# A change to a kernel

A Trainium2 kernel in raw Bass for eight cores. Each change is traced through the code before it is run; then its result is given, and at the end why.

## The inputs

From the reference program:

~~~python
D_MODEL = 1024
BATCH = 1
SEQ = 4096
DEPTH = 1
GRID_W = 64
CTX_LEN = 256
D_MIX = D_MODEL
D_A = D_MIX // 2
D_B = D_MIX - D_A
CHUNK = 128
SGU_GROUPS = 4
SGU_CH = D_A // SGU_GROUPS
NA_HEAD_DIM = 64
NA_HEADS = D_B // NA_HEAD_DIM
WIN_R = 8
WIN_C = 16
D_IN = 3 * D_A + 4 * D_B
BRANCH_WIDTHS = (D_A, D_A, D_A, D_B, D_B, D_B, D_B)
SPLIT_POINTS = tuple(int(s) for s in np.cumsum(BRANCH_WIDTHS)[:-1])
KV_START = 3 * D_A + D_B
KV_END = 3 * D_A + 3 * D_B
EPS = 1e-6
NEG_INF = -1e30
kernel_name = "hybrid_sgu_natten_prefix_block"
_drawn_inputs = setup_inputs
def setup_inputs(seed: int = 0) -> dict:
    key = jax.random.key(seed)
    ks = jax.random.split(key, 16)
    f32 = jnp.float32
    nrm = lambda k, shape: jax.random.normal(k, shape, dtype=f32)
    return {
        "x": nrm(ks[0], (BATCH, SEQ, D_MODEL)),
        "c": nrm(ks[1], (BATCH, D_MODEL)),
        "ctx": nrm(ks[2], (BATCH, CTX_LEN, D_MODEL)),
        "c_ctx": nrm(ks[3], (D_MODEL,)),
        "w_ada": nrm(ks[4], (DEPTH, D_MODEL, 3 * D_MODEL)) * (0.5 * D_MODEL ** -0.5),
        "b_ada": nrm(ks[5], (DEPTH, 3 * D_MODEL)) * 0.02,
        "norm_g": 1.0 + 0.02 * nrm(ks[6], (DEPTH, D_MODEL)),
        "w_in": nrm(ks[7], (DEPTH, D_MODEL, D_IN)) * D_MODEL ** -0.5,
        "sgu_norm_g": 1.0 + 0.02 * nrm(ks[8], (DEPTH, D_A)),
        "w_spatial": nrm(ks[9], (DEPTH, SGU_GROUPS, CHUNK, CHUNK)) * CHUNK ** -0.5,
        "b_spatial": nrm(ks[10], (DEPTH, SGU_GROUPS, CHUNK)) * 0.02,
        "q_norm_g": 1.0 + 0.02 * nrm(ks[11], (DEPTH, NA_HEAD_DIM)),
        "k_norm_g": 1.0 + 0.02 * nrm(ks[12], (DEPTH, NA_HEAD_DIM)),
        "rpb": nrm(ks[13], (DEPTH, NA_HEADS, 2 * WIN_R - 1, 2 * WIN_C - 1)) * 0.02,
        "w_out": nrm(ks[14], (DEPTH, D_MIX, D_MODEL)) * D_MIX ** -0.5,
    }
def setup_inputs(seed=0):
    import zlib
    import numpy as np
    out = dict(_drawn_inputs(seed))
    spreads = {}
    factors = {'ctx': 5.773,
     'b_ada': 6.379,
     'norm_g': 8.0,
     'sgu_norm_g': 8.0,
     'b_spatial': 8.0,
     'q_norm_g': 8.0,
     'k_norm_g': 8.0,
     'rpb': 8.0}
    for name, (base, spread) in spreads.items():
        noise = np.random.default_rng([zlib.crc32(name.encode()), seed]).standard_normal(out[name].shape)
        drawn = base * np.exp(spread * noise) if base else spread * noise
        out[name] = __import__('jax').numpy.asarray(drawn.astype(out[name].dtype))
    for name, factor in factors.items():
        out[name] = (out[name] * factor).astype(out[name].dtype)
    return out
~~~

## The kernel

This version passes the check below. Parts that the changes do not touch are left out, as marked.

~~~python
from contextlib import ExitStack
import numpy as np
import concourse.bass as bass
from concourse import mybir
F32 = mybir.dt.float32
F32R = mybir.dt.float32r
ACT = mybir.ActivationFunctionType
ALU = mybir.AluOpType
AX = mybir.AxisListType
CORES = 8
P = 128
D = 1024
KT = D // P
SEQ, CTX = 4096, 256
DA = 512
GROUPS = 4
H, DH = 8, 64
GW = 64
ROWS = SEQ // GW // CORES
OWN = ROWS * GW
OT = OWN // P
WR, WC = 8, 16
RPR, RPC = 2 * WR - 1, 2 * WC - 1
SLOTS = 2 * ROWS
LT = SLOTS * GW // P
TILES = LT + CTX // P
GR, HC = 4, 32
NG = OWN // P
# ... lines 29 to 37 stand in the diff
ITEMS = NG * H
EPS = 1e-6
MASKED = 1e30
HIGHEST = 3.0e38
FIRST = OT
LATE = FIRST - 1
RAW = 4
EARLY_SUMS = 2
RAMP = 6
BRING = 4
PAIRS = 8 // 2
PRING = 4
SRING = 4
# ... lines 51 to 54 left out
SLOT_OF = [GR + 2 * i for i in range(OT)] + [0, 2, GR + ROWS, GR + ROWS + 2]
B_MOD, QUADS = 4, 4
B_SUMS, B_FIRST = (0, 1, 2, 3), 3
# ... lines 58 to 62 left out
B_SCORE = (2, 0)
B_PT, B_O = 4, (6, 7)
B_OUT = (2, 3, 0, 1, 4, 5, 6, 7)
HALF = KT // 2
GROUPED = ((0,), (1,), (2, 3), (4, 5), (6, 7))
# ... lines 68 to 80 left out
def build_program(nc):
    def inp(name, shape):
        return nc.dram_tensor(name, shape, F32, kind="ExternalInput").ap()
# ... lines 84 to 90 left out
    w_d = inp("weights", [NW, P, DA])
    ws_d = inp("w_spatial_t", [P, GROUPS * P])
    bs_d = inp("b_spatial", [1, GROUPS * P])
    sgu_d = inp("sgu_norm_g", [1, DA])
    rpb_d = inp("rpb_rows", [NG // 2, H * TR * TW])
    mask_d = inp("mask", [NG, P, LAT])
    y_d = nc.dram_tensor("y", [D, OWN], F32, kind="ExternalOutput").ap()
    v_d = nc.dram_tensor("v_rows", [2, SLOTS, KC, DA], F32, kind="Internal").ap()
    table_d = nc.dram_tensor("bias_tables", [NG, HC, H * TR, KC], F32, kind="Internal").ap()
    es = ExitStack()
    def sb(name, shape, dt=F32, stack=es):
        return stack.enter_context(nc.sbuf_tensor(name, shape, dt))
    def overlay(name, *stages):
        made, most = [], 0
        for stage in stages:
            with ExitStack() as here:
                made.append([sb(n, s, dt, here) for n, s, dt in stage])
            most = max(most, sum(int(np.prod(s[1:])) for _, s, _ in stage))
        sb(name, [P, most])
        return made
    def sem(name):
        return es.enter_context(nc.semaphore(name))
    ident = sb("ident", [P, P])
# ... lines 114 to 121 left out
    h_sumsq, h_meansq, h_rstd = (sb(n, [P, 2, H]) for n in ("h_sumsq", "h_meansq", "h_rstd"))
    v_sumsq, v_meansq, v_rstd = (sb(n, [P, OT, GROUPS]) for n in ("v_sumsq", "v_meansq", "v_rstd"))
    least, den, rden_col = sb("least", [P, SRING]), sb("den", [P, 2, H]), sb("rden_col", [P, H])
    bias, mask = [sb(f"bias{i}", [P, KEYS]) for i in range(BRING)], [sb(f"mask{i}", [P, LAT]) for i in range(2)]
    w_a = sb("w_a", [P, KT, 2, DA], F32R)
    raw = [sb(f"w_raw{i}", [P, DA]) for i in range(RAW)]
    act_hi, act_lo = sb("act_hi", [P, KT, OWN], F32R), sb("act_lo", [P, KT, OWN], F32R)
    v_ctx = sb("v_ctx", [P, CTX // P, DA])
    (w_mod, x_T), (k_T,) = overlay(
        "at_keys", [("mod_blocks", [P, 3, KT, 2 * P], F32), ("x_T", [P, KT, FIRST * P], F32)],
# ... lines 132 to 148 stand in the diff
        [("x_cols", [P, KT, P], F32), ("hf0", [P, GROUPS * P], F32), ("hf1", [P, GROUPS * P], F32)]
        + [(n, [P, KT, P], F32R) for n in ("s_hi0", "s_hi1", "s_lo0", "s_lo1")]
        + [("v_sb0", [P, DA], F32), ("v_sb1", [P, DA], F32)],
        [("spread_pad", [P, OT * DA], F32), ("gate_cond", [P, D], F32), ("gate_tanh", [P, D], F32),
         ("branch_pad", [P, 2 * OWN], F32), ("w_gate0", [P, D], F32), ("w_gate1", [P, D], F32)],
        [("v_gate", [P, OT, DA], F32), ("mixed", [P, GROUPS, OWN], F32)]
        + [(f"branch{c}", [P, OWN], F32) for c in range(GROUPS)],
        [(f"v_win{i}", [P, DA], F32) for i in range(LC)]
        + [(f"v_win{LC + i}", [P, DA], F32) for i in range(LC)]
        + [("stream_pad", [P, GROUPS * OWN], F32), ("rden", [P, DA], F32)])
    x_cols, hf0, hf1, s_hi0, s_hi1, s_lo0, s_lo1, v_sb0, v_sb1 = streaming
    hf, s_hi, s_lo, v_sb = (hf0, hf1), (s_hi0, s_hi1), (s_lo0, s_lo1), (v_sb0, v_sb1)
    gate_cond, gate_tanh, w_gate = spreading[1], spreading[2], spreading[4:6]
    v_gate, mixed, branch = gating[0], gating[1], gating[2:]
    v_win, rden = (attending[:LC], attending[LC:2 * LC]), attending[-1]
# ... lines 164 to 171 stand in the diff
    gate_cond_in = sem("gate_cond_in")
    x_in = [sem(f"x_in{i}") for i in range(2)]
    x_first_in = [sem(f"x_first_in{i}") for i in range(KT // 2)]
    wmod_in = [sem(f"w_mod_in{i}") for i in range(3)]
    raw_in = [sem(f"w_raw_in{i}") for i in range(RAW)]
    wgate_in = [sem(f"w_gate_in{i}") for i in range(2)]
    v_out = [sem(f"v_out{i}") for i in range(2)]
    table_out = sem("table_out")
    vwin_in = [[sem(f"v_win_in{i}_{j}") for j in range(LC)] for i in range(2)]
    bias_in = [sem(f"bias_in{i}") for i in range(BRING)]
# ... lines 182 to 185 left out
        sem(n) for n in ("consts_ready", "cond_tanhed", "cond_cleared", "cond_made", "picked", "pick_made"))
    mods_summed, mods_taken, mods_turned, cols_made = (
        sem(n) for n in ("mods_summed", "mods_taken", "mods_turned", "cols_made"))
# ... lines 189 to 192 left out
        sem(n) for n in ("ones_ready", "first_squared", "first_added", "first_summed", "first_meaned", "first_rooted"))
# ... lines 194 to 200 left out
    gb_done, gb_tanhed, gb_silued = sem("gb_done"), sem("gb_tanhed"), sem("gb_silued")
    va_done, va_gelued, va_squared, va_meaned, va_rooted, va_normed = (
        sem(f"va_{n}") for n in ("done", "gelued", "squared", "meaned", "rooted", "normed"))
    mix_done, mix_biased = sem("mix_done"), sem("mix_biased")
    ua_done, ua_gelued = sem("ua_done"), sem("ua_gelued")
    branch_used = sem("branch_used")
    ga_done, ga_tanhed, ga_silued, outa_made, outa_rounded, outa_split = (
# ... lines 208 to 214 stand in the diff
    recip_made, recip_ready, recip_turned, gate_scaled, outb_made, outb_rounded, outb_split, outb_split_pool = (
        sem("recip_made"), sem("recip_ready"), sem("recip_turned"), sem("gate_scaled"), sem("outb_made"), sem("outb_rounded"),
        sem("outb_split"), sem("outb_split_pool"))
    product, result_ready = sem("product"), sem("result_ready")
    def w_slot(n):
        if n < NKV:
            return (w_b if n % 2 else w_a)[:, n // 2]
# ... lines 222 to 230 left out
    def group_of(j):
        return next(i for i, group in enumerate(GROUPED) if j in group)
    def mod_places(j):
        at = 4 * GROUPED[group_of(j)].index(j)
        return banks[:, B_MOD, at:at + 2], banks[:, B_MOD, at + 2:at + 4]
    late_loads = {BRING + 2 + k: NIN + HALF + k for k in range(HALF)} | {2 * H + 4 + k: NIN + KT + k for k in range(RAW)}
    def h_seq(t, half):
        return KT + 2 * (t - FIRST) + half
    def h_parts(t, half):
        ks = slice(4 * half, 4 * half + 4)
        return s_hi[t % 2][:, ks], s_lo[t % 2][:, ks]
    def three_products(bank, left, right, first, last):
# ... lines 243 to 248 stand in the diff
        return banks[:, turn_bank(t)].rearrange("p (h c) -> p h c", h=H // 2), hi, lo
    def query_piece(t, row):
        groups, at = slice(t // 2 * 2, t // 2 * 2 + 2), slice(2 * (t % 2) + row, P, GR)
        src = banks[:, TOK_BANKS[t]].rearrange("p (h r b c) -> p h r b c", h=H // 2, r=2, b=2)[:, :, row]
        return src, *(q[:, part, :, groups, at] for part in range(2))
    def group_tokens(ap, g):
        rg, half = divmod(g, 2)
        rows = ap[:, :, rg * GR * GW:(rg + 1) * GR * GW].rearrange("p a (r c) -> p a r c", c=GW)
        return rows[:, :, :, half * HC:(half + 1) * HC]
    with es, nc.Block() as block:
        @block.sync
        def _(sp):
            def load_x(t):
                if t >= FIRST + 2:
                    sp.wait_ge(x_squared, t - FIRST - 1)
                sp.dma_start(x_place(t)[:], x_d[t]).then_inc(x_arrived(t)[0], 16)
            def load_first(i):
                sp.dma_start(x_T[:, 2 * i:2 * i + 2].rearrange("p k c -> p (k c)"), x_first_d[i]
                             ).then_inc(x_first_in[i], 16)
            def load_columns(t):
                if t > FIRST:
                    sp.wait_ge(h_made, h_seq(t, 0))
                sp.dma_start(x_cols[:], x_cols_d[t - FIRST]).then_inc(columns_in, 16)
            def load_mod(j):
                if j >= 3:
                    sp.wait_ge(mods_summed, group_of(j - 3) + 1)
                sp.dma_start(w_mod[:, j % 3].rearrange("p k c -> p (k c)"), wmod_d[j]).then_inc(wmod_in[j % 3], 16)
            def load_w(n):
                if n >= RAW:
                    sp.wait_ge(*split_count(n - RAW))
                sp.dma_start(raw[n % RAW][:], w_d[n]).then_inc(raw_in[n % RAW], 16)
            def store_v(t):
                sp.wait_ge(v_copied, t + 1)
                for half in range(2):
                    for r in range(2):
                        at = r * GW + half * TPAD
                        sp.dma_start(v_d[half, SLOT_OF[t] + r], v_sb[t % 2][at:at + KC, :]).then_inc(v_out[t % 2], 16)
            for i in range(2):
                load_first(i)
            sp.dma_start(cols[:], cols_d).then_inc(cols_in, 16)
# ... lines 289 to 310 left out
            for t in range(LATE, TILES):
# ... lines 312 to 317 left out
                if t - LATE < NG:
                    g = t - LATE
                    at = g // 2 * (H * TR * TW) + TPAD + WC - 1 - g % 2 * (WC // 2)
                    sp.dma_start(table_d[g].rearrange("q n c -> n q c"),
                                 bass.AP(rpb_d.tensor, at, [[TW, H * TR], [-1, HC], [1, KC]])).then_inc(table_out, 16)
            sp.wait_ge(x_squared, TILES - FIRST)
            sp.dma_start(ws_T[:].rearrange("p g c -> p (g c)"), ws_d).then_inc(spatial_in, 16)
            sp.dma_start(bs_bc[:].rearrange("p g c -> p (g c)"), bs_d.to_broadcast([P, GROUPS * P])
                         ).then_inc(spatial_in, 16)
            sp.dma_start(sgu_bc[:], sgu_d.to_broadcast([P, DA])).then_inc(spatial_in, 16)
            for n in range(NKV, NKV + KT):
                load_w(n)
            sp.wait_ge(v_done, TILES)
            sp.dma_start(gate_cond[:], cond_d.to_broadcast([P, D])).then_inc(gate_cond_in, 16)
            for b in range(2):
                sp.wait_ge(v_out[b], V_STORES * 16 * LT // 2)
            def load_gate(k):
                if k >= 2:
                    sp.wait_ge(gate_used, k - 1)
                sp.dma_start(w_gate[k % 2][:], wgate_d[k]).then_inc(wgate_in[k % 2], 16)
            def load_values(g, j):
                if g == 0 and j == 0:
                    sp.wait_ge(mix_done, OT)
                elif g == 1 and j == 0:
                    sp.wait_ge(outa_made, GROUPS)
# ... lines 343 to 358 stand in the diff
                    sp.wait_ge(bias_ready, H * (g - 1))
                sp.dma_start(mask[g % 2][:], mask_d[g]).then_inc(mask_in[g % 2], 16)
            load_gate(0)
            load_gate(1)
            gate_after = {NKV + KT + RAW: 2, NKV + KT + RAW + 1: 3, POOL_SPLITS[0]: 4, POOL_SPLITS[1]: 5,
                          POOL_SPLITS[KT - 1] + 1 + RAW: 6, POOL_SPLITS[KT - 1] + 2 + RAW: 7}
            first_u, first_ga = NKV + 3 * KT, NKV + 4 * KT
            for n in range(NKV + KT, NIN):
# ... lines 367 to 369 left out
                if n == first_u:
                    sp.wait_ge(table_out, 16 * NG)
                    load_mask(0)
                    load_bias(0)
                if first_u + 1 <= n < first_u + BRING:
                    load_bias(n - first_u)
                if n == first_u + BRING + 2:
                    load_mask(1)
                if n >= NIN - LC:
                    load_values(0, n - NIN + LC)
            for n in range(NIN, NIN + BRING):
                load_w(n)
            for t in range(BRING, ITEMS):
                g, h = divmod(t, H)
# ... lines 384 to 386 left out
                if g and h < LC:
                    load_values(g, h)
                if h == 2 and 1 < g + 1 < NG:
                    load_mask(g + 1)
            sp.wait_ge(scored, ITEMS // 2)
            for i in range(KT // 2):
                sp.dma_start(x_res[:, 2 * i:2 * i + 2].rearrange("p k c -> p (k c)"), x_first_d[i]).then_inc(xres_in, 16)
            for n in range(NIN + KT + RAW, NW):
                load_w(n)
            for n in range(KT):
                sp.wait_ge(result_ready, n + 1)
                sp.dma_start(y_d[n * P:(n + 1) * P, :], result[n % 4][:]).then_inc(y_out[n % 4], 16)
            for b in range(4):
                sp.wait_ge(y_out[b], 16 * KT // 4)
        @block.gpsimd
        def _(pool):
            nc.gpsimd.memset(ident[:], 0.0).then_inc(ident_cleared, 1)
            nc.gpsimd.memset(minus_half[:], -0.5).then_inc(half_ready, 1)
            pool.wait_ge(ident_cleared, 1)
            nc.gpsimd.affine_select(out=ident[:], in_=ident[:], compare_op=ALU.not_equal, fill=1.0, base=0,
                                    pattern=[[-1, P]], channel_multiplier=1).then_inc(ident_ready, 1)
            nc.gpsimd.memset(cond_st[:], 0.0).then_inc(cond_cleared, 1)
# ... lines 409 to 415 stand in the diff
                                        ALU.pow).then_inc(x_rooted, 1)
            def root_heads(i):
                pool.wait_ge(meaned, i + 1)
                if i >= 2:
                    pool.wait_ge(qk_normed, i - 1)
                nc.gpsimd.tensor_tensor(h_rstd[:, i % 2], h_meansq[:, i % 2], minus_half[:, 0:H], ALU.pow).then_inc(rooted, 1)
# ... lines 422 to 440 left out
                split_w(n)
            for t in range(OT):
                pool.wait_ge(va_meaned, t + 1)
                nc.gpsimd.tensor_tensor(v_rstd[:, t], v_meansq[:, t], minus_half[:, 0:GROUPS],
                                        ALU.pow).then_inc(va_rooted, 1)
            def mask_bias(t):
# ... lines 447 to 453 stand in the diff
                pool.wait_ge(branch_used, GROUPS)
                nc.gpsimd.tensor_tensor(branch[c][:], branch[c][:], mixed[:, c, :], ALU.mult
                                        ).then_inc(outa_made, 1)
            for t in range(BRING):
                mask_bias(t)
            mix_gate(0)
            mask_bias(BRING)
            mask_bias(BRING + 1)
            for c in range(1, GROUPS):
                mix_gate(c)
                mask_bias(BRING + 1 + c)
# ... lines 465 to 473 left out
            for t in range(BRING + 1 + GROUPS, ITEMS):
                mask_bias(t)
                if t >= 2 * H and t % H == 0:
                    split_outputs(t // H - 2)
                k, odd = divmod(t - RAMP - BRING, 2)
# ... lines 479 to 482 left out
            split_outputs(NG - 2)
        @block.tensor
        def _(pe):
            def spread_rstd(t):
# ... lines 487 to 489 left out
                nc.tensor.transpose(banks[:, B_RSTD, 0:P], x_rstd[:, t:t + 1].to_broadcast([P, P]), ident[:]
                                    ).then_inc(rstd_spread, 1)
            def tile_product(t, bank, weights, k):
                rows = slice(t * P, (t + 1) * P) if t < OT else slice(0, P)
                left = ((act_hi, act_lo) if t < OT else (s_hi[t % 2], s_lo[t % 2]))
                return three_products(banks[:, bank], [a[:, k, rows] for a in left],
                                      [weights[:, k, 0, :], weights[:, k, 1, :]], k == 0, k == KT - 1)
            def turn_heads(i, bank):
                pe.wait_ge(qk_normed, i + 1)
                for k in range(H // 2):
                    at = slice(k * P, (k + 1) * P)
                    last = nc.tensor.transpose(banks[:, bank, at], qkn[i % 2][:, at], ident[:])
# ... lines 502 to 512 left out
            def warm(count):
                for _ in range(count):
                    nc.tensor.matmul(banks[:, FIRST_K[0], 0:P], ident[:], ident[:], start=True, stop=True)
            warm(WARM_UP)
            pe.wait_ge(first_added, KT - 1)
            for t in range(FIRST):
                last = nc.tensor.matmul(banks[:, B_SUMS[t], 0:2], squares_T[:, 0, t * P:(t + 1) * P], ones[:],
                                        start=True, stop=True)
            last.then_inc(first_summed, 1)
            def sum_mods(i):
# ... lines 523 to 529 left out
                places = sorted(j % 3 for j in group)
                slots = slice(places[0], places[-1] + 1, max(places[-1] - places[0], 1))
                for k in range(KT):
                    rows = slice(k % QUADS * (P // QUADS), (k % QUADS + 1) * (P // QUADS))
                    last = nc.tensor.matmul(banks[rows, B_MOD, 0:2 * P * len(group)], cond_st[:, k, :],
                                            w_mod[:, slots, k, :], start=(k < QUADS), stop=(k >= KT - QUADS))
                last.then_inc(mods_summed, 1)
            def turn_mods(i):
# ... lines 538 to 540 left out
                places = sorted(j % 3 for j in GROUPED[i])
                for j in GROUPED[i]:
                    for s in range(2):
                        at = (2 * places.index(j % 3) + s) * P
                        last = nc.tensor.matmul(mod_places(j)[s], mod_part[i % 2][:, at:at + P], pick[:],
# ... lines 546 to 549 left out
            for t in range(FIRST):
                last = nc.tensor.transpose(banks[:, B_FIRST, t * P:(t + 1) * P],
                                           x_rstd[:, t:t + 1].to_broadcast([P, P]), ident[:])
# ... lines 553 to 555 left out
            for j in range(KT):
                pe.wait_ge(h_split, j + 1)
                for weights, first_banks, done in ((w_a, FIRST_K, k_done), (w_b, FIRST_V, v_done)):
                    pe.wait_ge(w_split, 2 * j + 1 + int(weights is w_b))
                    for t, bank in enumerate(first_banks):
# ... lines 561 to 570 left out
            def keys(t):
# ... lines 572 to 588 left out
            for t in range(FIRST, TILES):
# ... lines 590 to 592 left out
                keys(t)
                values(t)
            def block_of_products(n, block_banks, by_tokens, free, done, between=lambda step: None):
                for step, pairs in enumerate(STEPS):
                    for k, c in pairs:
# ... lines 598 to 601 left out
                        at, w = slice(c * P, (c + 1) * P), w_slot(n + k)
# ... lines 603 to 606 left out
                        last = three_products(banks[:, block_banks[c]], left, right, k == 0, k == KT - 1)
# ... lines 608 to 631 left out
            def mix(step):
# ... lines 633 to 635 left out
                for t in range(OT):
                    pe.wait_ge(va_normed, t + 1)
                    for g in range(GROUPS):
                        at = slice(g * P, (g + 1) * P)
                        last = nc.tensor.matmul(banks[:, TOK_BANKS[t], at], v_gate[:, t, at], ws_T[:, g, :],
# ... lines 641 to 643 left out
            def score(u):
                g, pair = divmod(u, PAIRS)
                rg, half = divmod(g, 2)
                if u:
                    pe.wait_ge(added, 2 * u)
                else:
                    pe.wait_ge(ua_gelued, GROUPS)
                    pe.wait_ge(turned_split, TILES + OT)
# ... lines 652 to 662 stand in the diff
            def turn_probs(t):
                pe.wait_ge(exped, t + 1)
                if t == 0:
                    pe.wait_ge(ga_silued, 2)
# ... lines 667 to 675 stand in the diff
                pe.wait_ge(p_copied_a, 2 * u + 2)
                pe.wait_ge(p_copied_d, 2 * u + 2)
                if pair == 0:
                    if g >= 2:
                        pe.wait_ge(outb_made, g - 1)
                    else:
                        pe.wait_ge(ga_silued, 3 + g)
# ... lines 683 to 696 stand in the diff
                if g:
                    pe.wait_ge(outb_made, g)
                else:
                    pe.wait_ge(ga_silued, GROUPS)
                for a in range(GROUPS):
                    at = slice(a * P, (a + 1) * P)
                    last = nc.tensor.transpose(banks[:, B_O[1 - g % 2], at], rden[:, at], ident[:])
                last.then_inc(recip_turned, 1)
            def out_products(n, second):
                half, c = divmod(n, GROUPS)
                n0 = NIN + second * KT + half * (KT // 2)
                for j in range(KT // 2):
# ... lines 709 to 711 left out
                    w, at = w_slot(n0 + j), slice(c * P, (c + 1) * P)
                    last = three_products(banks[:, B_OUT[n]], (w[:, 0, at], w[:, 1, at]),
# ... lines 714 to 745 left out
            turn_denominators(NG - 1)
# ... lines 747 to 753 left out
            pe.wait_ge(outb_made, NG)
            for n in range(6, KT):
                out_products(n, False)
            pe.wait_ge(outb_split_pool, NG - 1)
# ... lines 758 to 761 left out
        def _(act):
            def round_w(n):
# ... lines 764 to 772 left out
                nc.scalar.activation(w_slot(n)[:, 0, :], raw[n % RAW][:], ACT.Copy).then_inc(w_hi, 1)
# ... lines 774 to 779 left out
            def take_mods(j):
# ... lines 781 to 783 left out
                part = slice(0, 2 * P * len(GROUPED[j]))
                nc.scalar.activation(mod_part[j % 2][:, part], banks[:, B_MOD, part], ACT.Copy).then_inc(mods_taken, 1)
            def tanh_cond():
                act.wait_ge(cols_in, 16)
                nc.scalar.activation(cond_tanh[:], cols[:, C_COND:C_COND + 2 * KT], ACT.Tanh, scale=0.5
# ... lines 789 to 792 left out
            def take_first():
                nc.scalar.activation(rstd_bc[:], banks[:, B_FIRST], ACT.Copy).then_inc(first_taken, 1)
            def round_first_h(j):
                act.wait_ge(x_scaled, j + 1)
                act.wait_ge(cols_made, j + 1)
                nc.scalar.activation(act_hi[:, j, 0:FIRST * P], x_T[:, j], ACT.Identity, scale=a_col[:, 0, j:j + 1],
                                     bias=b_col[:, 0, j:j + 1]).then_inc(h_rounded, 1)
            def round_h(t, half):
# ... lines 801 to 804 left out
                for k in range(4):
                    j, at = 4 * half + k, slice(k * P, (k + 1) * P)
                    last = nc.scalar.activation(h_parts(t, half)[0][:, k], hf[s % 2][:, at], ACT.Identity,
                                                bias=b_col[:, int(t >= LT), j:j + 1])
                last.then_inc(h_rounded, 1)
            def square_heads(i):
# ... lines 811 to 818 left out
                nc.scalar.activation(squares[:], banks[:, bank], ACT.Square).then_inc(squared, 1)
            def copy_v(t):
# ... lines 821 to 823 left out
                nc.scalar.activation(v_sb[t % 2][:] if t < LT else v_ctx[:, t - LT, :], banks[:, v_bank(t)],
                                     ACT.Copy).then_inc(v_copied, 1)
            def round_keys(t):
                act.wait_ge(turned, t + 1)
                src, hi, _ = key_places(t)
                nc.scalar.activation(hi, src, ACT.Identity, scale=cols[:, C_GK:C_GK + 1]).then_inc(turned_hi, 1)
            def round_queries(t):
                act.wait_ge(turned, TILES + t + 1)
                for row in range(2):
                    src, hi, _ = query_piece(t, row)
                    last = nc.scalar.activation(hi, src, ACT.Identity, scale=gq[:])
# ... lines 835 to 885 left out
            nc.scalar.activation(gate_tanh[:], gate_cond[:], ACT.Tanh, scale=0.5).then_inc(gate_tanhed, 1)
# ... lines 887 to 897 left out
            for c in range(GROUPS):
                act.wait_ge(gb_done, c + 1)
                nc.scalar.activation(sg_T[:, c, :], banks[:, COL_BANKS[c]], ACT.Tanh, scale=0.5).then_inc(gb_tanhed, 1)
# ... lines 901 to 905 left out
            for t in range(OT):
                act.wait_ge(va_done, t + 1)
                nc.scalar.activation(v_gate[:, t, :], banks[:, TOK_BANKS[t]], ACT.Gelu).then_inc(va_gelued, 1)
# ... lines 909 to 913 left out
                for g in range(GROUPS):
                    at = slice(g * P, (g + 1) * P)
                    last = nc.scalar.activation(squares[:, at], v_gate[:, t, at], ACT.Square,
# ... lines 917 to 923 left out
            for c in range(GROUPS):
                act.wait_ge(ua_done, c + 1)
                act.wait_ge(mix_biased, OT)
                nc.scalar.activation(branch[c][:], banks[:, COL_BANKS[c]], ACT.Gelu).then_inc(ua_gelued, 1)
            for k in range(HALF, KT):
                round_w(n + k)
            n += KT
            def exp_item(t):
                act.wait_ge(added, t + 1)
                g, h = divmod(t, H)
# ... lines 934 to 949 stand in the diff
                act.wait_ge(branch_used, c + 1)
                nc.scalar.activation(branch[c][:], banks[:, TOK_BANKS[c]], ACT.Tanh, scale=0.5
                                     ).then_inc(ga_tanhed, 1)
            def round_outa(c):
                act.wait_ge(outa_made, c + 1)
                act.wait_ge(ga_done, GROUPS)
                nc.scalar.activation(act_hi[:, c, :], branch[c][:], ACT.Copy).then_inc(outa_rounded, 1)
# ... lines 957 to 972 left out
            for t in range(RAMP, ITEMS + 2):
# ... lines 974 to 981 left out
                if t >= H + 5 and t % H == 5:
                    g = t // H - 1
                    act.wait_ge(outb_made, g + 1)
                    nc.scalar.activation(group_tokens(act_hi[:, 4:8], g), group_tokens(sg_T[:], g), ACT.Copy
                                         ).then_inc(outb_rounded, 1)
            act.wait_ge(outb_made, NG)
            nc.scalar.activation(group_tokens(act_hi[:, 4:8], NG - 1), group_tokens(sg_T[:], NG - 1), ACT.Copy
# ... lines 989 to 992 left out
        def _(dve):
# ... lines 994 to 1002 left out
            def modulate(t, half):
# ... lines 1004 to 1007 left out
                for k in range(4):
                    j, at = 4 * half + k, slice(k * P, (k + 1) * P)
                    last = nc.vector.scalar_tensor_tensor(
                        out=hf[s % 2][:, at], in0=x_cols[:, j], scalar=a_col[:, c, j:j + 1],
                        in1=banks[:, B_RSTD, 0:P], op0=ALU.mult, op1=ALU.mult)
                last.then_inc(h_made, 1)
            def split_h(t, half):
# ... lines 1015 to 1017 left out
                for k in range(4):
                    j, at = 4 * half + k, slice(k * P, (k + 1) * P)
# ... lines 1020 to 1023 left out
            def sum_heads(i):
# ... lines 1025 to 1027 left out
                nc.vector.tensor_reduce(h_sumsq[:, i % 2], squares[:].rearrange("p (h d) -> p h d", h=H), AX.X, ALU.add
# ... lines 1029 to 1032 left out
                nc.vector.tensor_scalar(h_meansq[:, i % 2], h_sumsq[:, i % 2], 1.0 / DH, EPS, ALU.mult, ALU.add).then_inc(meaned, 1)
            def norm_heads(i):
# ... lines 1035 to 1038 left out
                nc.vector.tensor_tensor(
                    qkn[i % 2][:].rearrange("p (h d) -> p h d", h=H), banks[:, bank].rearrange("p (h d) -> p h d", h=H),
                    h_rstd[:, i % 2].unsqueeze(2).to_broadcast([P, H, DH]), ALU.mult).then_inc(qk_normed, 1)
# ... lines 1042 to 1056 left out
            def make_cols(j):
                dve.wait_ge(mods_turned, group_of(j) + 1)
                shift, scale = mod_places(j)
                nc.vector.tensor_scalar(b_col[:, :, j], shift, cols[:, C_SHIFT + j:C_SHIFT + j + 1], None, ALU.add)
                nc.vector.tensor_scalar(a_col[:, :, j], scale, scale1[:, j:j + 1],
# ... lines 1062 to 1067 left out
            def scale_x(j):
                if j == 0:
                    dve.wait_ge(first_spread, 1)
                    rows = banks[:, B_FIRST]
                else:
                    dve.wait_ge(first_taken, 1)
                    rows = rstd_bc[:]
                nc.vector.tensor_tensor(x_T[:, j], x_T[:, j], rows, ALU.mult).then_inc(x_scaled, 1)
# ... lines 1076 to 1089 left out
            nc.vector.scalar_tensor_tensor(out=cond_st[:, :, 0:2].rearrange("p k c -> p c k"), in0=halves(cond_tanh[:]),
# ... lines 1091 to 1093 left out
            nc.vector.tensor_reduce(pick[:], ident[:].rearrange("p (q c) -> p c q", q=QUADS)[:, 0:2, :], AX.X, ALU.add
# ... lines 1095 to 1099 left out
            nc.vector.tensor_scalar(gq[:], cols[:, C_GQ:C_GQ + 1], -DH ** -0.5, None, ALU.mult
# ... lines 1101 to 1104 left out
            nc.vector.tensor_scalar(x_meansq[:, 0:FIRST], banks[:, B_SUMS[0]:B_SUMS[-1] + 1, 0], 1.0 / D, EPS, ALU.mult, ALU.add
# ... lines 1106 to 1163 left out
            def sum_gate(k):
                dve.wait_ge(wgate_in[k % 2], 16 * (k // 2 + 1))
                nc.vector.tensor_tensor_reduce(
                    out=w_gate[k % 2][:], in0=w_gate[k % 2][:], in1=gate_cond[:], scale=0.5, scalar=0.0,
# ... lines 1168 to 1190 left out
            for c in range(GROUPS):
                dve.wait_ge(gb_tanhed, c + 1)
                nc.vector.scalar_tensor_tensor(out=sg_T[:, c, :], in0=sg_T[:, c, :], scalar=1.0,
                                               in1=banks[:, COL_BANKS[c]], op0=ALU.add, op1=ALU.mult
# ... lines 1195 to 1206 left out
            def norm_values(t):
                dve.wait_ge(va_rooted, t + 1)
                for g in range(GROUPS):
                    at = slice(g * P, (g + 1) * P)
# ... lines 1211 to 1225 left out
            for t in range(OT):
                dve.wait_ge(mix_done, t + 1)
                nc.vector.tensor_tensor(mixed[:, :, t * P:(t + 1) * P],
                                        banks[:, TOK_BANKS[t]].rearrange("p (g c) -> p g c", g=GROUPS), bs_bc[:],
# ... lines 1230 to 1236 left out
                                               in1=mixed[:, c, :], op0=ALU.mult, op1=ALU.mult).then_inc(branch_used, 1)
            for k in range(HALF, KT):
                split_w(n + k)
            def add_bias(t):
                dve.wait_ge(scored, t // 2 + 1)
                dve.wait_ge(bias_ready, t + 1)
# ... lines 1243 to 1252 stand in the diff
                dve.wait_ge(p_turned, t + 1)
                if t >= PRING:
                    dve.wait_ge(summed_v, (t - PRING) // 2 + 1)
                nc.vector.tensor_copy(p_T[t % PRING][:, LC:, :],
                                      banks[:, B_PT + 1, 0:CTX].rearrange("p (j c) -> p j c", j=2)
                                      ).then_inc(p_copied_d, 1)
            def silu_gate(c):
                dve.wait_ge(ga_tanhed, c + 1)
                nc.vector.scalar_tensor_tensor(out=branch[c][:], in0=branch[c][:], scalar=1.0,
                                               in1=banks[:, TOK_BANKS[c]], op0=ALU.add, op1=ALU.mult
# ... lines 1263 to 1280 left out
            def invert(g):
                dve.wait_ge(exped, H * (g + 1))
# ... lines 1283 to 1286 left out
                nc.vector.tensor_scalar(rden[:].rearrange("p (h d) -> p h d", h=H),
                                        rden_col[:].unsqueeze(2).to_broadcast([P, H, DH]), 0.5, None, ALU.mult
                                        ).then_inc(recip_ready, 1)
            def by_group(bank):
                return banks[:, bank].rearrange("p (a c r) -> p a r c", a=GROUPS, r=GR)
# ... lines 1292 to 1300 left out
            for t in range(RAMP, ITEMS + 2):
                if t < ITEMS:
                    add_bias(t)
                if t % H == 0:
                    invert(t // H - 1)
                copy_probs(t - 2)
                if t >= H + 2 and t % H == 2:
                    scale_gate(t // H - 1)
                if t >= H + 4 and t % H == 4:
                    gate_outputs(t // H - 1)
            scale_gate(NG - 1)
            gate_outputs(NG - 1)
            dve.wait_ge(outb_rounded, NG)
            nc.vector.tensor_tensor(group_tokens(act_lo[:, 4:8], NG - 1), group_tokens(sg_T[:], NG - 1),
                                    group_tokens(act_hi[:, 4:8], NG - 1).bitcast(F32), ALU.subtract
# ... lines 1316 to 1320 left out
            for n in range(KT):
# ... lines 1322 to 1324 left out
                nc.vector.scalar_tensor_tensor(out=result[n % 4][:], in0=banks[:, B_OUT[n]], scalar=gate_col[:, n:n + 1],
                                               in1=x_res[:, n], op0=ALU.mult, op1=ALU.add).then_inc(result_ready, 1)
def grid_row(core, slot):
    if core == 0 and slot == 0:
        return WR - 1
    return min(max(ROWS * core - GR + slot, 0), SEQ // GW - 1)
def window_masks(core):
    rows = SEQ // GW
    masks = np.full((NG, HC, GR, KR, KC), MASKED, np.float32)
    for g in range(NG):
        rg, half = divmod(g, 2)
        for qr in range(GR):
            r = ROWS * core + GR * rg + qr
            r0 = min(max(r - WR // 2, 0), rows - WR)
            for kr in range(KR):
                slot = GR * rg + kr
                row = ROWS * core - GR + slot
                if core == 0 and rg == 0 and kr == 0:
# ... lines 1343 to 1345 left out
                for qc in range(HC):
                    c0 = min(max(half * HC + qc - WC // 2, 0), GW - WC)
                    first = c0 - half * TPAD
                    masks[g, qc, qr, kr, first:first + WC] = 0.0
    return masks.reshape(NG, P, LAT)
def kernel(x, c, ctx, c_ctx, w_ada, b_ada, norm_g, w_in, sgu_norm_g, w_spatial, b_spatial, q_norm_g, k_norm_g, rpb,
# ... lines 1352 to 1355 left out
    x2, ctx2 = f(x)[0].reshape(SEQ // GW, GW, D), f(ctx)[0].reshape(CTX // P, P, D)
    column = lambda v: f(v).reshape(-1, P).T
    cond = f(c).reshape(1, D)
    b = f(b_ada)[0]
    both = lambda v: np.tile(f(v)[0], 2)[:, None]
    cols = np.concatenate([column(f(norm_g)[0]), column(b[:D]), column(b[D:2 * D]), column(b[2 * D:]),
                           column(cond), column(c_ctx),
                           both(q_norm_g), both(k_norm_g)], axis=1)
    channels = f(w_ada)[0].T.reshape(3, KT, P, D)
    w_mod = f(w_ada)[0][:, :2 * D].reshape(KT, P, 2, KT, P).transpose(3, 1, 0, 2, 4).reshape(KT, P, 2 * D)
# ... lines 1366 to 1371 stand in the diff
        "cols": cols, "cond": cond, "w_mod": w_mod, "w_gate": w_gate, "weights": weights,
        "w_spatial_t": f(w_spatial)[0].transpose(2, 0, 1).reshape(P, GROUPS * P),
        "b_spatial": f(b_spatial)[0].reshape(1, GROUPS * P), "sgu_norm_g": f(sgu_norm_g),
    }
    padded = np.zeros((H, RPR, TW), np.float32)
    padded[:, :, TPAD:TPAD + RPC] = f(rpb)[0]
    in_maps = []
    for core in range(CORES):
        slots = [SLOT_OF[t] + r for t in range(LT) for r in range(2)]
        tiles = x2[[grid_row(core, s) for s in slots]].reshape(LT, P, D)
        rows = np.concatenate([tiles, ctx2])
        table_rows = [list(range(TR)) for _ in range(NG // 2)]
        if core == 0:
            table_rows[0][:GR] = range(RPR - GR, RPR)
        in_maps.append({
            **shared, "x_rows": rows, "x_first": rows[:FIRST].reshape(FIRST * P, KT // 2, 2, P).transpose(1, 3, 2, 0).reshape(
                KT // 2, P, 2 * FIRST * P), "x_columns": rows[FIRST:].reshape(-1, P, KT, P).transpose(0, 3, 2, 1), "mask": window_masks(core),
            "rpb_rows": np.stack([padded[:, picked] for picked in table_rows]).reshape(NG // 2, H * TR * TW)})
# ... lines 1390 to 1393 left out
    return np.concatenate([res.results[core]["y"].T for core in range(CORES)]).reshape(1, SEQ, D)
~~~

## The check

Each version is built for the chip and then run in the instruction-level simulator with its race detector on. The run must end, and the outputs must be finite and agree with the reference within bounds. A version can fail by a data race, a semaphore race, a deadlock, NaN or inf, wrong values, a read of memory that it has not written, or a refusal by the build. The simulator fills memory that was never written with NaN and refuses most reads of bytes that still belong to an earlier tile. The race detector takes semaphore waits and drains, with what follows from them, as order. Queue order serves between TensorE's matmuls and transposes, except in the row-tile case below; on another engine it does not order a compute instruction's write after an earlier compute instruction's read, whatever the distance. It also counts as data races, when nothing orders them, two engines on one PSUM bank and 32-partition quadrant, reads included; two matmuls from different row tiles of one tiling mode into one bank and quadrant; and two Pool instructions in which different Q7 cores both read or both write the same 16 partitions, the cores being counted from each operand's start partition. A wait on an engine's compute instruction covers its earlier compute instructions. Most reads of SBUF or PSUM bytes last written under another tensor's name are refused, padding included.

## Change 1, to the kernel above

~~~diff
--- before.py
+++ after.py
@@ -29,9 +29,13 @@
 KR, KC = GR + WR - 1, HC + WC // 2
 LAT = KR * KC
 KEYS = LAT + CTX
-CR = 3
-CHUNKS = [(r * KC, min(CR, KR - r) * KC) for r in range(0, KR, CR)] + [(LAT, P), (LAT + P, P)]
-LC = len(CHUNKS) - 2
+FULL = LAT // P
+REST = LAT - FULL * P
+LC = FULL + 1
+PLACES = LC + CTX // P
+LAT_AT, CTX_AT = (CTX, 0), (0, LAT)
+FULL_AT, REST_AT = (0, REST), (FULL * P, 0)
+ODD_AT = KEYS + DH - REST
 TR = KR + GR - 1
 TPAD = HC - WC // 2
 TW = RPC + 2 * TPAD + 1
@@ -132,17 +136,17 @@
         [("k_T", [P, 2, H // 2, SLOTS * GW + CTX], F32R)])
     (w_b,), (q, *more), out_bufs = overlay(
         "at_queries", [("w_b", [P, KT, 2, DA], F32R)],
-        [("q", [P, 2, H // 2, NG, P], F32R)] + [(f"scores{i}", [P, KEYS], F32) for i in range(2, SRING)]
-        + [(f"p_T{i}", [P, len(CHUNKS), P], F32) for i in range(2)],
+        [("q", [P, 2, H // 2, NG, P], F32R), ("scores1", [P, ODD_AT + KEYS], F32)]
+        + [(f"p_T{i}", [P, PLACES, P], F32) for i in range(2)],
         [("x_res", [P, KT, OWN], F32)] + [(f"result{i}", [P, OWN], F32) for i in range(4)])
     x_res, result = out_bufs[0], out_bufs[1:]
     x_t, (sg_T,) = overlay("at_silu", [(f"x_t{i}", [P, D], F32) for i in range(2)],
                            [("silu_gT", [P, GROUPS, OWN], F32)])
-    (cond_st, *mod_part), (qkn0, qkn1, _, squares), at_scores = overlay(
+    (cond_st, *mod_part), (qkn0, qkn1, _, squares), (scores0,) = overlay(
         "at_scores", [("cond_st", [P, KT, P // QUADS], F32)] + [(f"mod_part{i}", [P, 4 * P], F32) for i in range(2)],
         [("qkn0", [P, DA], F32), ("qkn1", [P, DA], F32), ("context_pad", [P, D], F32), ("squares", [P, DA], F32)],
-        [(f"scores{i}", [P, KEYS], F32) for i in range(2)])
-    qkn, scores = (qkn0, qkn1), (*at_scores, *more[:2])
+        [("scores0", [P, ODD_AT + KEYS], F32)])
+    qkn, scores = (qkn0, qkn1), (scores0, more[0])
     (_, squares_T, rstd_bc), streaming, spreading, gating, attending = overlay(
         "at_stream",
         [("first_pad", [P, 2 * D], F32), ("squares_T", [P, KT, FIRST * P], F32), ("rstd_bc", [P, FIRST * P], F32)],
@@ -164,8 +168,8 @@
     (junk,), (ws_T, bs_bc, sgu_bc), late_p_T = overlay(
         "at_spatial", [("junk", [P, D], F32)],
         [("ws_T", [P, GROUPS, P], F32), ("bs_bc", [P, GROUPS, P], F32), ("sgu_bc", [P, DA], F32)],
-        [(f"p_T{i}", [P, len(CHUNKS), P], F32) for i in (2, 3)])
-    p_T = (*late_p_T, *more[2:])
+        [(f"p_T{i}", [P, PLACES, P], F32) for i in (2, 3)])
+    p_T = (*late_p_T, *more[1:])
     banks = es.enter_context(nc.psum_tensor("banks", [P, 8, DA], F32))
     bank_pairs = banks[:].rearrange("p b c -> p (b c)")
     cols_in, spatial_in = sem("cols_in"), sem("spatial_in")
@@ -208,7 +212,7 @@
         sem(n) for n in ("ga_done", "ga_tanhed", "ga_silued", "outa_made", "outa_rounded", "outa_split"))
     gate_tanhed, gate_cond_ready, gate_used, gate_summed = (
         sem(n) for n in ("gate_tanhed", "gate_cond_ready", "gate_used", "gate_summed"))
-    bias_cleared, bias_ready = sem("bias_cleared"), sem("bias_ready")
+    bias_cleared, bias_ready, pad_cleared = sem("bias_cleared"), sem("bias_ready"), sem("pad_cleared")
     scored, added, exped = sem("scored"), sem("added"), sem("exped")
     p_turned, p_copied_a, p_copied_d, summed_v = (sem("p_turned"), sem("p_copied_a"), sem("p_copied_d"),
                                                   sem("values_summed"))
@@ -243,6 +247,14 @@
         nc.tensor.matmul(bank, left[0], right[0], start=first, stop=False)
         nc.tensor.matmul(bank, left[0], right[1], start=False, stop=False)
         return nc.tensor.matmul(bank, left[1], right[0], start=False, stop=last)
+    def score_place(t):
+        first = ODD_AT * (t % 2)
+        return scores[t // 2 % 2][:, first:first + KEYS]
+    def score_bank(parity):
+        return B_SCORE[parity] * DA + DA - (CTX, LAT)[parity]
+    def value_columns(h):
+        first = h % 2 * (DA // 2) + h // 2 * DH
+        return slice(first, first + DH)
     def key_places(t):
         at = SLOT_OF[t] * GW if t < LT else SLOTS * GW + (t - LT) * P
         hi, lo = (k_T[:, part, :, at:at + P] for part in range(2))
@@ -343,16 +355,20 @@
                 elif g >= 2:
                     sp.wait_ge(summed_v, PAIRS * (g - 1))
                 rg, half = divmod(g, 2)
-                rows = slice(GR * rg + CR * j, GR * rg + min(CR * (j + 1), KR))
-                sp.dma_start(v_win[g % 2][j][0:CHUNKS[j][1], :], v_d[half, rows].rearrange("r c d -> (r c) d")
-                             ).then_inc(vwin_in[g % 2][j], 16)
+                keys = v_d[half].rearrange("r c d -> (r c) d")
+                for parity in range(2):
+                    at, size = (0, P) if j < FULL else (parity * DH, REST)
+                    first = GR * rg * KC + (FULL_AT[parity] + j * P if j < FULL else REST_AT[parity])
+                    of = slice(parity * (DA // 2), (parity + 1) * (DA // 2))
+                    sp.dma_start(v_win[g % 2][j][at:at + size, of], keys[first:first + size, of]
+                                 ).then_inc(vwin_in[g % 2][j], 16)
             def load_bias(t):
                 if t >= BRING:
                     sp.wait_ge(added, t - BRING + 1)
                 g, h = divmod(t, H)
                 rows = bass.AP(table_d.tensor, (g * HC * H * TR + h * TR + GR - 1) * KC,
                                [[H * TR * KC, HC], [-KC, GR], [1, LAT]])
-                sp.dma_start(bias[t % BRING][:, 0:LAT], rows
+                sp.dma_start(bias[t % BRING][:, LAT_AT[t % 2]:LAT_AT[t % 2] + LAT], rows
                              ).then_inc(bias_in[t % BRING], 16)
             def load_mask(g):
                 if g >= 2:
@@ -409,7 +425,7 @@
             nc.gpsimd.memset(ones[:], 1.0).then_inc(ones_ready, 1)
             pool.wait_ge(half_ready, 1)
             for b in range(BRING):
-                nc.gpsimd.memset(bias[b][:, LAT:KEYS], 0.0).then_inc(bias_cleared, 1)
+                nc.gpsimd.memset(bias[b][:, CTX_AT[b % 2]:CTX_AT[b % 2] + CTX], 0.0).then_inc(bias_cleared, 1)
             def root_x(t):
                 pool.wait_ge(x_meaned, t - FIRST + 1)
                 nc.gpsimd.tensor_tensor(x_rstd[:, t:t + 1], x_meansq[:, t:t + 1], minus_half[:, 0:1],
@@ -447,7 +463,8 @@
                 g, b = t // H, t % BRING
                 pool.wait_ge(bias_in[b], 16 * (t // BRING + 1))
                 pool.wait_ge(mask_in[g % 2], 16 * (g // 2 + 1))
-                nc.gpsimd.tensor_tensor(bias[b][:, 0:LAT], mask[g % 2][:], bias[b][:, 0:LAT],
+                at = slice(LAT_AT[t % 2], LAT_AT[t % 2] + LAT)
+                nc.gpsimd.tensor_tensor(bias[b][:, at], mask[g % 2][:], bias[b][:, at],
                                         ALU.subtract).then_inc(bias_ready, 1)
             def mix_gate(c):
                 pool.wait_ge(ga_silued, c + 1)
@@ -652,11 +669,11 @@
                 latent = [k_T[:, part, pair, 0:SLOTS * GW].rearrange("p (r c) -> p r c", c=GW)[
                     :, GR * rg:GR * rg + KR, half * TPAD:half * TPAD + KC] for part in range(2)]
                 context = [k_T[:, part, pair, SLOTS * GW:] for part in range(2)]
-                for keys, first, size in ((latent, -LAT, LAT), (context, 0, CTX)):
+                for keys, places, size in ((latent, LAT_AT, LAT), (context, CTX_AT, CTX)):
                     for q_part, k_part in PARTS:
                         for parity in range(2):
                             rows = slice(parity * DH, (parity + 1) * DH)
-                            at = B_SCORE[parity] * DA + DA + first
+                            at = score_bank(parity) + places[parity]
                             last = nc.tensor.matmul(bank_pairs[:, at:at + size], q[rows, q_part, pair, g, :],
                                                     keys[k_part][rows], start=(q_part + k_part == 0), stop=(q_part == 1))
                 last.then_inc(scored, 1)
@@ -667,9 +684,15 @@
                 else:
                     pe.wait_ge(p_copied_a, t)
                     pe.wait_ge(p_copied_d, t)
-                for j, (first, n) in enumerate(CHUNKS):
+                parity = t % 2
+                if t in (1, 3):
+                    pe.wait_ge(pad_cleared, (t + 1) // 2)
+                firsts = [ODD_AT * parity + LAT_AT[parity] + FULL_AT[parity] + j * P for j in range(FULL)]
+                firsts += [KEYS - REST] + [ODD_AT * parity + CTX_AT[parity] + j * P for j in range(CTX // P)]
+                for j, first in enumerate(firsts):
                     at = B_PT * DA + j * P
-                    last = nc.tensor.transpose(bank_pairs[0:n, at:at + P], scores[t % SRING][:, first:first + n], ident[:])
+                    if j != FULL or parity:
+                        last = nc.tensor.transpose(bank_pairs[:, at:at + P], scores[t // 2 % 2][:, first:first + P], ident[:])
                 last.then_inc(p_turned, 1)
             def sum_values(u):
                 g, pair = divmod(u, PAIRS)
@@ -683,14 +706,16 @@
                     if g:
                         pe.wait_ge(gate_scaled, g)
                 at = slice(pair * P, (pair + 1) * P)
-                for j, (_, n) in enumerate(CHUNKS):
+                for j in (*range(FULL), *range(LC, PLACES), FULL):
                     if j < LC and pair == 0:
-                        pe.wait_ge(vwin_in[g % 2][j], 16 * (g // 2 + 1))
+                        pe.wait_ge(vwin_in[g % 2][j], 32 * (g // 2 + 1))
                     for parity in range(2):
-                        t, h = 2 * u + parity, 2 * pair + parity
-                        v = v_win[g % 2][j][0:n, h * DH:(h + 1) * DH] if j < LC else v_ctx[:, j - LC, h * DH:(h + 1) * DH]
+                        rows, probs = slice(0, P), p_T[(2 * u + parity) % PRING]
+                        if j == FULL:
+                            rows, probs = slice(parity * DH, parity * DH + REST), p_T[(2 * u + 1) % PRING]
+                        v = (v_win[g % 2][j] if j < LC else v_ctx[:, j - LC])[rows, value_columns(2 * pair + parity)]
                         last = nc.tensor.matmul(banks[parity * DH:(parity + 1) * DH, B_O[g % 2], at], v,
-                                                p_T[t % PRING][0:n, j, :], start=(j == 0), stop=(j == len(CHUNKS) - 1))
+                                                probs[rows, j, :], start=(j == 0), stop=(j == FULL))
                 last.then_inc(summed_v, 1)
             def turn_denominators(g):
                 pe.wait_ge(recip_ready, g + 1)
@@ -934,16 +959,16 @@
                 if g >= 2 and h == 0:
                     act.wait_ge(recip_ready, g - 1)
                 s = t % SRING
-                nc.scalar.activation(scores[s][:], scores[s][:], ACT.Exp, scale=-1.0,
+                nc.scalar.activation(score_place(t), score_place(t), ACT.Exp, scale=-1.0,
                                      bias=least[:, s:s + 1], accum_out=den[:, g % 2, h:h + 1]
                                      ).then_inc(exped, 1)
             def copy_probs(t):
                 act.wait_ge(p_turned, t + 1)
                 if t >= PRING:
                     act.wait_ge(summed_v, (t - PRING) // 2 + 1)
-                rows = CHUNKS[0][1]
-                nc.scalar.activation(p_T[t % PRING][0:rows, 0:LC, :],
-                                     banks[0:rows, B_PT].rearrange("p (j c) -> p j c", j=LC), ACT.Copy
+                filled = FULL + t % 2
+                nc.scalar.activation(p_T[t % PRING][:, 0:filled, :],
+                                     banks[:, B_PT, 0:filled * P].rearrange("p (j c) -> p j c", j=filled), ACT.Copy
                                      ).then_inc(p_copied_a, 1)
             def tanh_gate(c):
                 act.wait_ge(ga_done, c + 1)
@@ -1243,10 +1268,12 @@
                 if t == 0:
                     dve.wait_ge(bias_cleared, BRING)
                 if t >= SRING:
-                    dve.wait_ge(p_turned, t - SRING + 1)
-                at, s = B_SCORE[t % 2] * DA + DA - LAT, t % SRING
+                    dve.wait_ge(p_turned, (t - SRING) // 2 * 2 + 2)
+                at, s = score_bank(t % 2), t % SRING
+                if t in (0, 2):
+                    nc.vector.memset(scores[t // 2][:, KEYS:ODD_AT], 0.0).then_inc(pad_cleared, 1)
                 nc.vector.tensor_tensor_reduce(
-                    out=scores[s][:], in0=bank_pairs[:, at:at + KEYS], in1=bias[t % BRING][:], scale=1.0,
+                    out=score_place(t), in0=bank_pairs[:, at:at + KEYS], in1=bias[t % BRING][:], scale=1.0,
                     scalar=HIGHEST, op0=ALU.add, op1=ALU.min, accum_out=least[:, s:s + 1]
                 ).then_inc(added, 1)
             def copy_probs(t):
@@ -1366,6 +1393,7 @@
     w_gate = channels[2]
     blocks = f(w_in)[0].reshape(KT, P, 7, DA).transpose(2, 0, 1, 3)
     u_a, v_a, g_a, q_b, k_b, v_b, g_b = blocks
+    v_b = v_b.reshape(KT, P, H // 2, 2, DH).transpose(0, 1, 3, 2, 4).reshape(KT, P, DA)
     out = f(w_out)[0].reshape(2, KT // 2, P, 2, DA).transpose(0, 3, 1, 2, 4).reshape(2 * KT, P, DA)
     weights = np.concatenate([np.stack([k_b, v_b], axis=1).reshape(2 * KT, P, DA), q_b, g_b, v_a, u_a, g_a, out])
     shared = {
~~~

### Trace

1. The diff in order.
   - Constants: `CHUNKS` goes; `FULL`, `REST`, `PLACES`, `LAT_AT`, `CTX_AT`, `FULL_AT`, `REST_AT`, `ODD_AT` arrive.
   - Overlays: four score buffers become `scores0` and `scores1`, each holding two items; the `p_T` sizes are renamed.
   - Semaphore: `pad_cleared` is new.
   - Helpers: `score_place`, `score_bank`, `value_columns`.
   - SP: two DMAs per `v_win` slot; bias columns depend on parity.
   - Pool: bias memset and mask subtraction move with parity.
   - PE: score columns, transposes and value sums change.
   - ACT: exp place and `copy_probs` width change.
   - DVE: `add_bias` wait, pad memset and places change.
   - Host: `v_b` columns are permuted.

2. Numbers. KR = 11, KC = 40, LAT = 440, KEYS = 696, FULL = 3, REST = 56, LC = 4, PLACES = 6, ODD_AT = 696+64-56 = 704. The old list had chunks of 120, 120, 120, 80, 128 and 128, also six places with LC = 4. The `p_T` and `v_win` sizes stay.

3. Space. `scores0` is 704+696 = 1400 words, in an overlay whose largest stage is 512+512+1024+512 = 2560. `at_queries` holds 4096+1400+1536 = 7032, under `w_b` at 8192. Neither overlay grows. `scores0` ends before `squares` at 2048. `x_res` is 4096 words and covers exactly `q`, so its load after `scored` is unaffected.

4. PSUM score places. Even: `score_bank` = 1024+512-256 = 1280, context 1280..1536 in bank 2, latent 1536..1976 in bank 3. Odd: 512-440 = 72, latent 72..512 in bank 0, context 512..768 in bank 1. No matmul crosses a bank. Each region's first product has start in its own bank, so no start clears another open group. DVE reads 696 contiguous columns from the same base.

5. Bias. Even slots have context zeros at 0..256 and latent at 256..696; odd slots have latent 0..440 and zeros 440..696. BRING = 4 makes `b % 2` equal `t % 2`. The memset, DMA and subtraction therefore cover each slot completely, under its own name, and `bias_cleared` is still awaited at t=0.

6. Are the transposed columns the right keys? Even full places start at 256, 384, 512 and end at 640; context starts at 0 and 128. Odd full places start at 704+0+56 = 760, then 888, 1016, ending at 1144; context starts at 1144 and 1272, ending at 1400. The shared place starts at 640: rows 0..55 are even keys 384..439, rows 56..63 the pad 696..704, rows 64..119 odd keys 0..55, and rows 120..127 repeat odd keys 56..63. All columns lie inside the tensor.

7. Who writes the pad? `memset(scores[t // 2][:, KEYS:ODD_AT], 0.0)` at t=0 and t=2, under the names `scores0` and `scores1`. PE waits `pad_cleared` 1 at t=1 and 2 at t=3; both increments come from DVE in order. Nothing else writes those eight columns while scores live, so they stay zero for later reuse. The memset follows the `scored` wait, after PE has read the old `qkn1` or `w_b` bytes; that wait also covers PE's earlier instructions.

8. Is a score place overwritten early? `add_bias(4)` waits `p_turned` 2, so items 0 and 1 are both turned, including the joint read of item 0's tail. `add_bias(5)` also needs 2. A middle trip, t=18, needs 16, covering items 14 and 15; t=31 needs 30-4+2 = 28, covering item 27. Even writes end at 696 and odd ones begin at 704, so exp and add never overlap across the pair. `least[s]` is also safe, since a turned item has been exped.

9. Can the stronger wait hang? In the printed DVE loop, t=6 now needs `p_turned` 4. At t=8 it needs 6, item 5 turned, but `copy_probs(5)` already demanded that at t=7. Score waits use even `added` counts, so PE never stands before turn t-3 on `added` t+1. The ramp is the remaining place: `add_bias(4)` rises from `p_turned` 1 to 2, and turning item 1 needs both copies of item 0. If DVE placed `add_bias(4)` before `copy_probs(0)`, or ACT placed `exp_item(4)` before it, that would be a cycle. The ramps on DVE and ACT are left out. The old `add_bias(5)` already needed `p_turned` 2, which places DVE's copy 0 before it, but not before item 4. This remains undecided rather than a shown fault.

10. Probability copies. Even items copy places 0..2 and odd items 0..3, all 128 rows. Even place 3 is neither written by its turn nor read. DVE copies places 4 and 5 from bank 5. `sum_values` uses `p_T[(2u+1)%4]` for the shared place in both parities, after both copy semaphores reach 2u+2. Reuse at t=4 and t=5 waits for `summed_v` 1, which covers every read in unit 0.

11. Value windows. For full j, even columns 0..255 load keys starting at 0, 128, 256, and odd columns 256..511 load 56, 184, 312. For j=3, even loads keys 384..439 at partitions 0..55, and odd keys 0..55 at 64..119. This matches step 6. With rg=1 the last key row is 160+440 = 600, below 640. Two DMAs give 32 per load, and PE waits 32 then 64. The Trainium skill's "DMA: Bandwidth & Descriptors" says that only the full count means all data landed; PE asks for the full total of both.
   - Earlier bytes: set 0 follows `mix_done`, set 1 follows `outa_made`, and g=2 waits `summed_v` 4. Extra rows 120..127 fall under the same waits.

12. Value columns. The host reshape gives column parity*256 + pair*64, and `value_columns(5)` = 256+128 = 384, matching head 5. Both window values and `v_ctx` come from the permuted projection. Output still goes to partitions parity*64 and columns pair*128, so later gating needs no permutation.

13. Accumulation and row tiles. The order is 0,1,2,4,5,3, with start at 0 and stop at 3. The final K=56 products start at partition 0 or 64, with both operands alike, and write output partitions 0..63 or 64..127. Do two row tiles meet in one bank and quadrant? The 64-row tiles write disjoint quadrants. The other value matmuls use all rows, another tiling mode. "PSUM — Partial Sum Buffer" in the Trainium skill reports the collision for different row tiles of one mode in one bank and quadrant. It also makes groups in different quadrants independent, so alternating parity keeps both sums.

14. Weighing. Layouts, key order, pad, ring waits and DMA counts agree. The riskiest new access is the transpose of columns 640..768, which reads the even item's tail; `(t - SRING) // 2 * 2 + 2` keeps it alive and `exped` t+1 makes it ready. The residual risk is a deadlock in the unseen ramp, ahead of a tiling objection to the K=56 products. The forecast is a pass.

Verdict before the run: it passes the check (chance of passing: 80 in 100).

### Result

The version passed the check. It also gave the right result on a Trainium2 chip.

## Why change 1 passed

A near version failed with a data race:

~~~text
RaceCondition: Single-core race (core 0)
READ(scores0) without proper synchronization with prior op WRITE(scores0) which is DVE instruction #340, but this READ is only synchronized with DVE instructions through #339.
Prior Instruction I-4266 : DVE TENSOR_TENSOR_REDUCE_ADD_MIN wait:S[p_turned]>=1 out=[dt.float32@scores0_set:[[1400, 128], [1, 696]], dt.float32@least_set:[[4, 128], [1, 1]]] in=[dt.float32@banks_set+1280:[[4096, 128], [1, 696]], dt.float32@bias0_set:[[696, 128], [1, 696]], 300000000000000000000000000000000000000, 1] isa_opcode=174 verify=True op_name=TENSOR_TENSOR_REDUCE_ADD_MIN rd1_en=True subdim=0 shape=CustomDveShape.TTSS imm2=0.0 row=2 perf_max=0 stateful=False 
[cut]
~~~

From that version to this one:

~~~diff
--- before.py
+++ after.py
@@ -1269,5 +1269,5 @@
                     dve.wait_ge(bias_cleared, BRING)
                 if t >= SRING:
-                    dve.wait_ge(p_turned, t - SRING + 1)
+                    dve.wait_ge(p_turned, (t - SRING) // 2 * 2 + 2)
                 at, s = score_bank(t % 2), t % SRING
                 if t in (0, 2):
~~~

The most fragile place is the shared transpose. In `turn_probs` for an odd item, `firsts` contains `KEYS - REST` = 640, so columns 640..767 are read. These hold the even item's last 56 probabilities (640..695), the pad (696..703) and the odd item's first 64. An even place is therefore still live after its own turn, until its odd partner has been turned.

Item 4 writes columns 0..695 of `scores0`, where item 0 was. `dve.wait_ge(p_turned, (t - SRING) // 2 * 2 + 2)` makes it wait for 2, and the second increment is on item 1's last transpose, after the shared read.

The near version waited for `t - SRING + 1` = 1, which proves only item 0's turn. Its message prints exactly that writer: `wait:S[p_turned]>=1`, output `[1, 696]` in `scores0`, bank base 1280, `bias0`. The reader is cut off. Item 0's own transposes are covered by `p_turned` 1, and item 4's exp and later reads follow its own write, so the one read of those columns left unordered is item 1's shared transpose. For odd items both formulas agree, for example 2 at t=5 and 28 at t=31, so no odd item was exposed.

The deciding rule comes from the stated check: semaphore waits give order, and a wait on PE's instruction covers PE's earlier ones. The bytes come from the code. The pad has its own guard: `pad_cleared` at t=1 and t=3.

The trace in hindsight. Step 8 decided it: item 4 waits for `p_turned` 2, "including the joint read of item 0's tail", and step 14 named that line as the riskiest. The near run confirms it. Step 9 left the start-up order open because the DVE and ACT ramps are left out; the passing run settles that the stronger wait causes no deadlock there. Step 13's row-tile doubt about the K=56 products was closed by disjoint quadrants; the check agrees, and the separate chip run gave the right result.

To carry over. When one read is made to span two neighbouring ring items, recheck the reuse wait of each: the earlier item's place may be rewritten only after the later item's read, so its count must rise to the pair's last unless an earlier wait of the writing engine already demanded that.
